# Decoder layer with causal convolution, multiscale pooling, squared-ReLU feed-forward network

A Trainium2 kernel in Tile, and a series of changes to it. Each change is traced through the code, then its result is given.

The kernel keeps all 288 tokens as columns of `xT` and streams weight blocks through the `wraw` and `wspl` pools. There each block is split into a rounded `hi` part and a remainder `lo`, so that every `gemm` takes three F32R products for each `k` and bank. `gemm` pops one weight group from `ready`, accumulates into PSUM tiles of the tags `ac`, `cv` or `ms`, and calls functions given in `between` at chosen `k`. VectorE, ScalarE and GpSimd apply the norms, the gated convolution, the pooling windows and the squared ReLU, and add the results into `xT`. Tracked tile dependences and slot releases order the engines; `chain` with `tc.issue_after` additionally fixes the order of the matmuls from the third convolution into the first feed-forward products.

## The reference

~~~python
import jax, jax.numpy as jnp
from jax import lax
import numpy as np
D_MODEL = 2048
BATCH = 1
SEQ = 256
DEPTH = 1
DEC_BATCH = 8
DEC_SEQ = 4
PAST_LEN = 2048
PAGE_SIZE = 128
D_MIX = D_MODEL
D_CONV = D_MIX // 2
N_CONV_HEADS = 4
D_POOL = D_MIX - D_CONV
N_POOL_GROUPS = 4
POOL_GROUP_W = D_POOL // N_POOL_GROUPS
POOL_WINDOWS = (2, 4, 8, 16)
POOL_MAX = 16
CONV_W = 31
D_FF = 4 * D_MODEL
D_IN = 2 * D_CONV + D_POOL
EPS = 1e-6
kernel_name = "hymba_style_conformer_conv_multiscale_pool_decoder_step"
def rmsnorm(x, g):
    xf = x.astype(jnp.float32)
    y = xf * lax.rsqrt(jnp.mean(xf * xf, axis=-1, keepdims=True) + EPS)
    return (y * g.astype(jnp.float32)).astype(x.dtype)
def layernorm(x, g, b):
    xf = x.astype(jnp.float32)
    mu = jnp.mean(xf, axis=-1, keepdims=True)
    var = jnp.mean(jnp.square(xf - mu), axis=-1, keepdims=True)
    y = (xf - mu) * lax.rsqrt(var + EPS)
    return (y * g.astype(jnp.float32) + b.astype(jnp.float32)).astype(x.dtype)
def depthwise_causal_conv(u_ext, w, b):
    c = u_ext.shape[-1]
    y = lax.conv_general_dilated(
        u_ext, w[:, None, :].astype(u_ext.dtype), window_strides=(1,), padding="VALID",
        dimension_numbers=("NWC", "WIO", "NWC"), feature_group_count=c)
    return y + b
def multiscale_pool(z_ext, pos0):
    bsz, L, _ = z_ext.shape
    H = POOL_MAX - 1
    T = L - H
    zf = z_ext.astype(jnp.float32).reshape(bsz, L, N_POOL_GROUPS, POOL_GROUP_W)
    cs = jnp.concatenate([jnp.zeros_like(zf[:, :1]), jnp.cumsum(zf, axis=1)], axis=1)
    win = jnp.array(POOL_WINDOWS, dtype=jnp.int32)
    hi = H + 1 + jnp.arange(T, dtype=jnp.int32)
    lo = hi[:, None] - win[None, :]
    g_idx = jnp.arange(N_POOL_GROUPS)[None, :]
    s = cs[:, hi] - cs[:, lo, g_idx]
    pos = pos0 + jnp.arange(T, dtype=jnp.int32)
    cnt = jnp.minimum(win[None, :], pos[:, None] + 1).astype(jnp.float32)
    d = s / cnt[None, :, :, None] - zf[:, H:]
    return d.astype(z_ext.dtype)
def trunk_layer(x, hist_conv, hist_pool, pos0, norm1_g, w_in, b_in, conv_w, conv_b,
                ln_g, ln_b, pool_w, pool_scale, w_out, norm2_g, w_ff1, w_ff2):
    bsz, T, _ = x.shape
    h = rmsnorm(x, norm1_g)
    proj = jnp.einsum("btd,de->bte", h, w_in) + b_in
    a, gate, z = proj[..., :D_CONV], proj[..., D_CONV:2 * D_CONV], proj[..., 2 * D_CONV:]
    u = a * jax.nn.sigmoid(gate)
    u_ext = jnp.concatenate([hist_conv.astype(u.dtype), u], axis=1)
    c = jax.nn.silu(layernorm(depthwise_causal_conv(u_ext, conv_w, conv_b), ln_g, ln_b))
    z_ext = jnp.concatenate([hist_pool.astype(z.dtype), z], axis=1)
    d = multiscale_pool(z_ext, pos0)
    p = jnp.einsum("btgc,gce->btge", d, pool_w).reshape(bsz, T, D_POOL) * pool_scale
    mix = jnp.concatenate([c, p], axis=-1)
    x = x + jnp.einsum("btm,md->btd", mix, w_out)
    h2 = rmsnorm(x, norm2_g)
    f = jnp.square(jax.nn.relu(jnp.einsum("btd,df->btf", h2, w_ff1)))
    x = x + jnp.einsum("btf,fd->btd", f, w_ff2)
    return x, u_ext[:, -(CONV_W - 1):], z_ext[:, -(POOL_MAX - 1):]
def setup_inputs(seed: int = 0) -> dict:
    key = jax.random.key(seed)
    ks = jax.random.split(key, 20)
    n = jax.random.normal
    f32 = jnp.float32
    return {
        "x_prompt": n(ks[0], (BATCH, SEQ, D_MODEL), f32),
        "x_sample": n(ks[1], (DEC_BATCH, DEC_SEQ, D_MODEL), f32),
        "state_conv": 0.5 * n(ks[2], (DEPTH, DEC_BATCH, CONV_W - 1, D_CONV), f32),
        "state_pool": n(ks[3], (DEPTH, DEC_BATCH, POOL_MAX - 1, D_POOL), f32),
        "norm1_g": 1.0 + 0.02 * n(ks[4], (DEPTH, D_MODEL), f32),
        "w_in": n(ks[5], (DEPTH, D_MODEL, D_IN), f32) * D_MODEL ** -0.5,
        "b_in": 0.02 * n(ks[6], (DEPTH, D_IN), f32),
        "conv_w": n(ks[7], (DEPTH, CONV_W, D_CONV), f32) * CONV_W ** -0.5,
        "conv_b": 0.02 * n(ks[8], (DEPTH, D_CONV), f32),
        "ln_g": 1.0 + 0.02 * n(ks[9], (DEPTH, D_CONV), f32),
        "ln_b": 0.02 * n(ks[10], (DEPTH, D_CONV), f32),
        "pool_w": n(ks[11], (DEPTH, N_POOL_GROUPS, POOL_GROUP_W, POOL_GROUP_W), f32) * POOL_GROUP_W ** -0.5,
        "pool_scale": 1.0 + 0.1 * n(ks[12], (DEPTH, D_POOL), f32),
        "w_out": n(ks[13], (DEPTH, D_MIX, D_MODEL), f32) * D_MIX ** -0.5,
        "norm2_g": 1.0 + 0.02 * n(ks[14], (DEPTH, D_MODEL), f32),
        "w_ff1": n(ks[15], (DEPTH, D_MODEL, D_FF), f32) * D_MODEL ** -0.5,
        "w_ff2": n(ks[16], (DEPTH, D_FF, D_MODEL), f32) * D_FF ** -0.5,
        "norm_f": 1.0 + 0.02 * n(ks[17], (D_MODEL,), f32),
    }
def reference(x_prompt, x_sample, state_conv, state_pool, norm1_g, w_in, b_in, conv_w, conv_b,
              ln_g, ln_b, pool_w, pool_scale, w_out, norm2_g, w_ff1, w_ff2, norm_f):
    xp, xs = x_prompt, x_sample
    conv_p, pool_p, conv_s, pool_s = [], [], [], []
    zc = jnp.zeros((BATCH, CONV_W - 1, D_CONV), x_prompt.dtype)
    zp = jnp.zeros((BATCH, POOL_MAX - 1, D_POOL), x_prompt.dtype)
    for l in range(DEPTH):
        params = (norm1_g[l], w_in[l], b_in[l], conv_w[l], conv_b[l], ln_g[l], ln_b[l],
                  pool_w[l], pool_scale[l], w_out[l], norm2_g[l], w_ff1[l], w_ff2[l])
        xp, cp, pp = trunk_layer(xp, zc, zp, 0, *params)
        xs, cs_, ps_ = trunk_layer(xs, state_conv[l], state_pool[l], PAST_LEN, *params)
        conv_p.append(cp); pool_p.append(pp); conv_s.append(cs_); pool_s.append(ps_)
    y_prompt = rmsnorm(xp, norm_f)
    y_sample = rmsnorm(xs, norm_f)
    new_conv_prompt = jnp.stack(conv_p, axis=0)
    new_pool_prompt = jnp.stack(pool_p, axis=0)
    new_conv_sample = jnp.stack(conv_s, axis=0)
    new_pool_sample = jnp.stack(pool_s, axis=0)
    return (y_prompt, y_sample, new_conv_prompt, new_pool_prompt, new_conv_sample, new_pool_sample)
_drawn_inputs = setup_inputs
def setup_inputs(seed=0):
    import zlib
    import numpy as np
    out = dict(_drawn_inputs(seed))
    spreads = {}
    factors = {'conv_b': 3.792, 'ln_g': 6.448, 'ln_b': 7.948, 'norm2_g': 3.435, 'norm_f': 2.812}
    for name, (base, spread) in spreads.items():
        noise = np.random.default_rng([zlib.crc32(name.encode()), seed]).standard_normal(out[name].shape)
        drawn = base * np.exp(spread * noise) if base else spread * noise
        out[name] = __import__('jax').numpy.asarray(drawn.astype(out[name].dtype))
    for name, factor in factors.items():
        out[name] = (out[name] * factor).astype(out[name].dtype)
    return out
~~~

## The kernel

This version passes the check below.

~~~python
import itertools
from contextlib import ExitStack, contextmanager, nullcontext
import concourse.bass as bass
import concourse.tile as tile
from concourse import mybir
from concourse._compat import with_exitstack
from concourse.masks import make_identity
F32 = mybir.dt.float32
F32R = mybir.dt.float32r
AF = mybir.ActivationFunctionType
ALU = mybir.AluOpType
AX = mybir.AxisListType
PSUM = bass.MemoryType.PSUM
P = 128
D = 2048
SEQ = 256
NB, NS = 8, 4
T = SEQ + NB * NS
TB = T // 3
DC = DP = 1024
DFF = 8192
CW = 31
CH = CW - 1
PH = 15
POOL_MAX = 16
EPS = 1e-6
KT = D // P
N8 = DC // P
WINDOWS = (2, 4, 8, 16)
FCH = 2048
US = CH + NS
UO = CH + SEQ
UL = UO + NB * US
ZS = PH + NS
ZO = PH + SEQ
ZL = ZO + NB * ZS
LATER = 1000000
GROUPS = (3, 2, 1, 0)
SEQUENCE = [(_s[0], int(_s[1])) for _s in "c0 c1 c2 c3 c4 p3 c5 p2 P3 c6 p1 P2 p0 c7 P1 P0".split()]
TURNS = ("c5", "c7")
def weight_blocks():
    yield "pool_w", 0, (0, P)
    for kind, i in SEQUENCE:
        if kind != "P":
            cols = (i * P, DC + i * P) if kind == "c" else (2 * DC + 2 * i * P, 2 * DC + (2 * i + 1) * P)
            for r in range(0, D, 1024):
                yield "w_in", r, cols
    for r in (DC, 0):
        for c in range(0, D, 256):
            yield "w_out", r, (c, c + P)
    for ch in range(0, DFF, FCH):
        for c in range(ch, ch + FCH, 256):
            for r in range(0, D, 1024):
                yield "w_ff1", r, (c, c + P)
        for c in range(0, D, 256):
            for r in range(ch, ch + FCH, 1024):
                yield "w_ff2", r, (c, c + P)
TURN = "110100" * 4 + "01" * 6 + "1100" * 3
WAYS = {"c2": "GVGV", "c3": "GDGG", "c4": "GDGD", "p3": "GDDG", "c5": "GDGD", "c": "GGGV", "p": "GVVG", "w": "GG", "ff": "VV"}
VEC = (("norm1_g", 16), ("b_in", 24), ("conv_b", 8), ("ln_g", 8), ("ln_b", 8), ("pool_scale", 8), ("norm2_g", 16), ("norm_f", 16))
OFF, NV = {}, 0
for _k, _n in VEC:
    OFF[_k] = NV
    NV += _n
NG = VEC[0][1]
CWO = NV
NV += N8 * CW
@with_exitstack
def trunk_kernel(ctx: ExitStack, tc: tile.TileContext, io):
    nc = tc.nc
    const = ctx.enter_context(tc.tile_pool(name="const", bufs=1))
    rowp = ctx.enter_context(tc.tile_pool(name="rowp", bufs=2))
    wraw = ctx.enter_context(tc.tile_pool(name="wraw", bufs=6))
    wspl = ctx.enter_context(tc.tile_pool(name="wspl", bufs=5))
    actp = ctx.enter_context(tc.tile_pool(name="actp", bufs=8))
    tmpp = ctx.enter_context(tc.tile_pool(name="tmpp", bufs=8))
    prdp = ctx.enter_context(tc.tile_pool(name="prdp", bufs=2))
    acc = ctx.enter_context(tc.tile_pool(name="acc", bufs=2, space=PSUM))
    cvp = ctx.enter_context(tc.tile_pool(name="cvp", bufs=2, space=PSUM))
    msp = ctx.enter_context(tc.tile_pool(name="msp", bufs=1, space=PSUM))
    seen = {}
    def nm(s):
        seen[s] = seen.get(s, 0) + 1
        return f"{s}{seen[s]}"
    @contextmanager
    def later(by=LATER):
        tc.cur_priority += by
        yield
        tc.cur_priority -= by
    def row(name):
        return rowp.tile([P, T], F32, name=nm(name), tag="row")
    def rows(t):
        return t[:, 1:3, :], t[:, 0:4:3, :]
    def act2(name, **kw):
        return rows(actp.tile([P, 4, T], F32R, name=nm(name), **(kw or {"tag": "act"})))
    def tmp(name, n=T, tag="tmp", bufs=2):
        return tmpp.tile([P, n], F32, name=nm(name), tag=tag, bufs=bufs)
    def ms(name):
        return msp.tile([P, 2, 512], F32, name=nm(name), tag="ms")
    def f32(t):
        return t.bitcast(F32)
    def both(r):
        return r[:, None, :T].to_broadcast([P, 2, T])
    def samples(ap, n):
        return ap.rearrange("p (b t) -> p b t", t=n)
    vec = const.tile([P, NV], F32, name="vec")
    xT = const.tile([P, KT, T], F32, name="xT")
    u_all = const.tile([P, N8, UL], F32, name="u_all")
    zp = ctx.enter_context(tc.tile_pool(name="zp", bufs=1))
    z_all = zp.tile([P, N8, ZL], F32, name="z_all", tag="z")
    def v(key, j):
        return vec[:, OFF[key] + j : OFF[key] + j + 1]
    def raw_tile():
        return wraw.tile([P, 4, 256], F32, name=nm("wr"), tag="wr")
    blocks = iter(range(5, io["w"].shape[0]))
    def load():
        src, raw = io["w"][next(blocks)], []
        for h in range(2):
            raw.append((raw_tile(), src[:, 4 * h : 4 * h + 4, :]))
            nc.sync.dma_start(*raw[-1])
        return raw
    def load_pool(g):
        raw, src = raw_tile(), io["w"][0]
        nc.sync.dma_start(raw[:, 0:2, :], src[:, 2 * g : 2 * g + 2, :])
        return raw
    raws = []
    def by_pair(t):
        return t[:].rearrange("p (i k) c -> p i k c", i=2)
    def first_weights(k, n, queue):
        if k % 2 == 0:
            raws.append(by_pair(raw_tile()))
        src = io["w"][1 + k // 8 : 4 + k // 8 : 2].rearrange("b p k c -> p b k c")
        queue.dma_start(raws[k // 2][:, :, k % 2 : k % 2 + n, :], src[:, :, k % 8 : k % 8 + n, :])
    def first_x(k, n):
        nc.sync.dma_start(xT[:, k : k + n, :], io["xT"][:, k : k + n, :])
    FIRST = [(0, 1), (1, 1)] + [(k, 2) for k in range(2, KT, 2)]
    first_weights(0, 1, nc.scalar)
    nc.sync.dma_start(vec[:, 0:NG], io["vec"][:, 0:NG])
    for k, n in FIRST[:6]:
        first_x(k, n)
        if k > 1:
            first_weights(k, n, nc.sync)
    ones = const.tile([P, P], F32, name="ones")
    nc.vector.memset(ones, 1.0 / DC)
    few = const.tile([P, 1], F32, name="few")
    def load_table(func, src):
        nc.scalar.activation(few[: src.shape[0], :], src, func)
    load_table(AF.Sqrt, ones[:, 0:1])
    first_weights(1, 1, nc.scalar)
    warm = ms("warm")
    for j in range(9):
        nc.tensor.matmul(warm[:, 0, 0:P], ones, ones, start=True, stop=True)
    ident = const.tile([TB, TB], F32, name="ident", padded_shape=[TB, TB + 40])
    make_identity(nc, ident)
    rcnt = const.tile([P, 2 * POOL_MAX - 3], F32, name="rcnt")
    for w in WINDOWS:
        for t in range(w - 1):
            nc.gpsimd.memset(rcnt[:, w - 2 + t : w - 1 + t], w / (t + 1))
    nc.gpsimd.memset(u_all[:, :, 0:CH], 0.0)
    means = const.tile([P, P], F32R, name="means")
    nc.vector.tensor_scalar(means, ones, DC / D, None, op0=ALU.mult)
    cst = const.tile([P, 32], F32, name="cst")
    eps, mean_d = cst[:, 0:1], cst[:, 1:2]
    nc.vector.memset(eps, EPS)
    nc.vector.memset(mean_d, 1.0 / D)
    def inverse_root(mean, root, y, out):
        nc.vector.reciprocal(y, root)
        nc.vector.scalar_tensor_tensor(out=root, in0=mean, scalar=EPS, in1=y, op0=ALU.add, op1=ALU.mult)
        nc.vector.scalar_tensor_tensor(out=root, in0=root, scalar=-0.5, in1=y, op0=ALU.mult, op1=ALU.mult)
        nc.vector.scalar_tensor_tensor(out=out, in0=root, scalar=1.5, in1=y, op0=ALU.add, op1=ALU.mult)
    def rsqrt_sums(parts, scale, after=None):
        pq = ms("pt")
        pt = pq[:, 0, :]
        for n, t in enumerate(parts):
            for j in range(3):
                last = mm(pt[:TB, j : j + 1], t[:, j * TB : (j + 1) * TB], ones[:, 0:1], start=n + j == 0, stop=n == len(parts) - 1 and j == 2)
        st = const.tile([TB, 12], F32, name=nm("st"))
        s = [st[:, 3 * j : 3 * j + 3] for j in range(4)]
        nc.vector.tensor_scalar(s[0], pt[:TB, 0:3], scale * DC, EPS, op0=ALU.mult, op1=ALU.add)
        nc.scalar.activation(s[1], s[0], AF.Sqrt)
        if after is not None:
            load_table(after, s[1][:, 0:1])
        nc.vector.reciprocal(s[2], s[1])
        nc.vector.tensor_tensor(s[3], s[2], s[2], op=ALU.mult)
        nc.vector.scalar_tensor_tensor(out=s[3], in0=s[3], scalar=-0.5, in1=s[0], op0=ALU.mult, op1=ALU.mult)
        nc.vector.scalar_tensor_tensor(out=s[2], in0=s[3], scalar=1.5, in1=s[2], op0=ALU.add, op1=ALU.mult)
        return s[2], pq[:, 1, :T], last
    def spread(sums):
        s, pr, _ = sums
        for j in range(3):
            last = mm(pr[:, j * TB : (j + 1) * TB], s[:, j : j + 1].to_broadcast([TB, P]), ident, start=j == 0, stop=j == 2)
        return pr, last
    turns = {}
    def split_part(raw, src, hi, lo, way):
        nc.scalar.copy(hi, raw)
        if way == "D":
            nc.scalar.activation(lo, f32(hi), AF.Copy, scale=-1.0)
            nc.gpsimd.dma_start(lo, src, accum_op=ALU.add)
        elif way == "V":
            nc.vector.tensor_tensor(lo, raw, f32(hi), op=ALU.subtract)
        else:
            for j in range(0, raw.shape[1], 2):
                nc.gpsimd.tensor_tensor(lo[:, j : j + 2, :], raw[:, j : j + 2, :], f32(hi[:, j : j + 2, :]), op=ALU.subtract)
    def spl():
        return [wspl.tile([P, 4, 256], F32R, name=nm("w" + part), tag="w" + part) for part in ("hi", "lo")]
    def columns(hi, lo, k, m):
        return hi[:, k, m * P : (m + 1) * P], lo[:, k, m * P : (m + 1) * P]
    def split(halves, stage="ff"):
        parts = []
        for raw, src in halves:
            turns[stage] = turns.get(stage, -1) + 1
            parts.append(spl())
            ways = WAYS.get(stage) or WAYS[stage[0]]
            split_part(raw, src, *parts[-1], ways[turns[stage] % len(ways)])
        return lambda k, m: columns(*parts[k // 4], k % 4, m)
    chain = []
    def mm(*args, **kw):
        with tc.issue_after(chain[-1]) if chain else nullcontext():
            last = nc.tensor.matmul(*args, **kw)
        if chain:
            chain[0] = last.ins
        return last
    def gemm(banks, rhs, m_outer=False, between={}, classes="", singly=False):
        n = len(rhs)
        gets = ready.pop(0)
        units = [(k, 2) for k in range(0, n, 2)]
        if singly:
            units = [(k, 1) for k in range(n)]
        pairs = [(k, width, m) for k, width in units for m in range(len(banks))]
        if m_outer:
            pairs.sort(key=lambda p: p[2])
        parts = {1: ((0, 0, 0), (0, 0, 1), (0, 1, 0)), 2: ((0, 0, 0), (1, 0, 0), (0, 1, 0), (1, 1, 0), (1, 0, 1), (0, 0, 1))}
        todo, begins = [], {}
        for k, width, m in pairs:
            if m == 0:
                begins[len(todo)] = k
            todo += [(k + d, m, w, x) for d, w, x in parts[width]]
        head = todo[: len(classes)]
        for j, c in enumerate(classes):
            todo[j] = next(p for p in head if (p[0] + p[3]) % 2 == int(c))
            head.remove(todo[j])
        ends = {m: [f(j for j, p in enumerate(todo) if p[1] == m) for f in (min, max)] for m in range(len(banks))}
        for j, (k, m, w, x) in enumerate(todo):
            if begins.get(j) in between:
                between[begins[j]]()
            last = mm(banks[m][:, :T], gets[k // 8](k % 8, m)[w], rhs[k][x], start=j == ends[m][0], stop=j == ends[m][1])
        ready.extend(itertools.islice(weights, 1))
        return last.ins
    def bank2():
        return acc.tile([P, 2, 512], F32, name=nm("ac"), tag="ac")
    def each(bk):
        return [bk[:, m, :] for m in range(2)]
    def halves(x2):
        return [(x2[0][:, m, :], x2[1][:, m, :]) for m in range(2)]
    hx, firsts = [], []
    def first_split(k0, n):
        for k in range(k0, k0 + n):
            if k % 2 == 0:
                hx.extend(halves(act2("hx")))
            hh, hl = hx[k]
            if k == 0:
                nc.vector.tensor_scalar(hh, xT[:, k, :], v("norm1_g", k), None, op0=ALU.mult)
            else:
                nc.scalar.activation(hh, xT[:, k, :], AF.Copy, scale=v("norm1_g", k))
            nc.vector.scalar_tensor_tensor(out=hl, in0=xT[:, k, :], scalar=v("norm1_g", k), in1=f32(hh), op0=ALU.mult, op1=ALU.subtract)
        if k0 % 2 == 0:
            firsts.append([by_pair(t) for t in spl()])
        at = slice(k0 % 2, k0 % 2 + n)
        raw, hi, lo = (t[:, :, at, :] for t in (raws[k0 // 2], *firsts[k0 // 2]))
        split_part(raw, None, hi, lo, "V")
    for j, (k, n) in enumerate(FIRST):
        if j >= 6:
            first_x(k, n)
            first_weights(k, n, nc.sync)
        first_split(k, n)
    nc.sync.dma_start(vec[:, NG:NV], io["vec"][:, NG:NV])
    korder = [2 * g + m for g in GROUPS for m in range(2)]
    def pool_weights(g):
        raw, (hi, lo) = load_pool(g), spl()
        split_part(raw[:, 0:2, :], None, hi[:, 0:2, :], lo[:, 0:2, :], "V")
        return lambda k, m: columns(hi, lo, k, m)
    def weight_groups():
        yield [lambda k, m, h=h: [t[:, m // 2, k % 2, m % 2 * P : (m % 2 + 1) * P] for t in firsts[4 * h + k // 2]] for h in range(2)]
        for kind, i in SEQUENCE[2:]:
            yield [pool_weights(i)] if kind == "P" else [split(load(), f"{kind}{i}") for _ in range(2)]
        for j in range(8):
            get = split(load(), f"w{j}")
            yield [lambda k, m, get=get: get(korder[k], m)]
        a, b = split(load()), split(load())
        yield [lambda k, m: (a, b)[m // 2](k, m % 2)]
        for _ in range(6):
            yield [split(load())]
        for _ in range(2 * DFF // 256):
            yield [split(load()) for _ in range(2)]
    weights = weight_groups()
    ready = [next(weights)]
    scratch = z_all[:].rearrange("p k t -> p (k t)")[:, 0 : 5 * 2 * T].rearrange("p (n k t) -> p n k t", n=5, t=T)
    tot = [scratch[:, 0], scratch[:, 1]]
    def squares():
        nc.scalar.copy(scratch[:, :, :, 0:1], f32(firsts[2][0])[:, 1, 1, 0:10].rearrange("p (n k t) -> p n k t", n=5, t=1))
        for q in range(8):
            xq = xT[:, 2 * q : 2 * q + 2, :]
            a = q // 4
            dst = scratch[:, 2 + q % 3] if q % 4 else tot[a]
            nc.scalar.activation(dst, xq, AF.Square)
            if q % 4:
                nc.vector.tensor_tensor(tot[a], tot[a], dst, op=ALU.add)
        nc.vector.tensor_tensor(tot[0], tot[0], tot[1], op=ALU.add)
        nc.vector.tensor_tensor(tot[0][:, 0, :], tot[0][:, 0, :], tot[0][:, 1, :], op=ALU.add)
        return [tot[0][:, 0, :]]
    rb = row("rb")
    cs, pcs = [], []
    sum_c = tmpp.tile([P, 2, T], F32, name="sum_c", tag="ag2", bufs=2)
    def history(i):
        nc.sync.dma_start(u_all[:, i, UO:UL], io["hist_c"][:, i, :])
    def conv_products(i, **kw):
        history(i)
        banks = each(bank2())
        gemm(banks, hx, **kw)
        return banks
    def conv_pair(i, banks):
        up = u_all[:, i, 0:UO]
        us = samples(u_all[:, i, UO:UL], US)
        ta, gate = [b[:, :T] for b in banks]
        for b in (gate, ta):
            nc.vector.tensor_tensor(b, b, rb, op=ALU.mult)
        tg = tmpp.tile([P, 2, T], F32, name=nm("tg"), tag="ag", bufs=2)[:, 0, :]
        nc.scalar.activation(tg, gate, AF.Sigmoid, bias=v("b_in", 8 + i))
        if i == N8 - 1:
            load_table(AF.Sqrt, tg[:, 0:1])
        for out, a, b in ((up[:, CH:UO], ta[:, :SEQ], tg[:, :SEQ]), (us[:, :, CH:US], samples(ta[:, SEQ:T], NS), samples(tg[:, SEQ:T], NS))):
            nc.vector.scalar_tensor_tensor(out=out, in0=a, scalar=v("b_in", i), in1=b, op0=ALU.add, op1=ALU.mult)
        if i % 2 == 0:
            cs.append(actp.tile([P, 2, T], F32, name=nm("c"), tag="c", bufs=4))
        c = cs[i // 2][:, i % 2, :]
        with later():
            if i % 2 == 0:
                pcs.append(cvp.tile([P, 2, SEQ], F32, name=nm("pc"), tag="cv"))
            pc = pcs[i // 2][:, i % 2, :]
            cwv = vec[:, CWO + i * CW : CWO + (i + 1) * CW]
            nc.scalar.activation(pc, up[:, 0:SEQ], AF.Identity, bias=v("conv_b", i), scale=cwv[:, 0:1])
            for w in range(1, CW):
                dst = pc if w < CW - 1 else c[:, 0:SEQ]
                nc.vector.scalar_tensor_tensor(out=dst, in0=up[:, w : w + SEQ], scalar=cwv[:, w : w + 1], in1=pc, op0=ALU.mult, op1=ALU.add)
            prd = prdp.tile([P, NB, NS, CW + 1], F32, name=nm("prd"), tag="prd")
            nc.scalar.activation(prd[:, :, :, CW], ones[:, 0 : NB * NS].rearrange("p (b t) -> p b t", t=NS), AF.Identity, bias=v("conv_b", i), scale=0.0)
            for t in range(NS):
                nc.gpsimd.tensor_tensor(prd[:, :, t, 0:CW], us[:, :, t : t + CW], cwv[:, None, :].to_broadcast([P, NB, CW]), op=ALU.mult)
            cso = c[:, SEQ:T]
            nc.vector.tensor_reduce(samples(cso, NS), prd, axis=AX.X, op=ALU.add)
            if i % 2 and 1 < i < N8 - 1:
                for m in range(2):
                    nc.gpsimd.tensor_tensor(sum_c[:, m, :], (cs[0] if i == 3 else sum_c)[:, m, :], cs[i // 2][:, m, :], op=ALU.add)
            if i == N8 - 2:
                for part in (sum_c[:, 1, :], c):
                    nc.gpsimd.tensor_tensor(sum_c[:, 0, :], sum_c[:, 0, :], part, op=ALU.add)
    dd = {}
    def pool_group(g):
        nc.sync.dma_start(z_all[:, 2 * g : 2 * g + 2, ZO:ZL], io["hist_p"][:, 2 * g : 2 * g + 2, :])
        bk = bank2()
        gemm(each(bk), hx)
        z = z_all[:, 2 * g : 2 * g + 2, :]
        tz = tmpp.tile([P, 2, T], F32, name=nm("tz"), tag="ag", bufs=2)
        nc.vector.tensor_tensor(tz, bk[:, :, :T], both(rb), op=ALU.mult)
        for m in range(2):
            b_in = v("b_in", 16 + 2 * g + m)
            nc.scalar.activation(z[:, m, PH:ZO], tz[:, m, 0:SEQ], AF.Identity, bias=b_in)
            nc.scalar.activation(samples(z[:, m, ZO:ZL], ZS)[:, :, PH:ZS], samples(tz[:, m, SEQ:T], NS), AF.Identity, bias=b_in)
        s, w = z, 1
        while w < WINDOWS[g]:
            s2 = tmpp.tile([P, 2, ZL], F32, name=nm("s"), tag="s", bufs=2)
            for m in range(2):
                nc.gpsimd.tensor_tensor(s2[:, m, 2 * w - 1 :], s[:, m, 2 * w - 1 :], s[:, m, w - 1 : ZL - w], op=ALU.add)
            s, w = s2, 2 * w
        d = tmpp.tile([P, 2, T], F32, name=nm("d"), tag="ag2", bufs=2)
        first_sums = s[:, :, PH : PH + w - 1]
        nc.gpsimd.tensor_tensor(first_sums, first_sums, rcnt[:, None, w - 2 : 2 * w - 3].to_broadcast([P, 2, w - 1]), op=ALU.mult)
        nc.vector.scalar_tensor_tensor(out=d[:, :, 0:SEQ], in0=s[:, :, PH:ZO], scalar=1.0 / w, in1=z[:, :, PH:ZO], op0=ALU.mult, op1=ALU.subtract)
        news = [x[:, :, ZO:ZL].rearrange("p m (b t) -> p m b t", t=ZS)[:, :, :, PH:] for x in (s, z)]
        for m in range(2):
            nc.gpsimd.tensor_scalar(news[0][:, m], news[0][:, m], 1.0 / w, None, op0=ALU.mult)
            nc.gpsimd.tensor_tensor(samples(d[:, m, SEQ:T], NS), news[0][:, m], news[1][:, m], op=ALU.subtract)
        dh, dl = act2("dx", tag="p", bufs=4)
        nc.scalar.copy(dh, d)
        nc.vector.tensor_tensor(dl, d, f32(dh), op=ALU.subtract)
        dd[g] = dh, dl
    mixp = {}
    def pool_products(g):
        bk = ms("pp")
        gemm(each(bk), halves(dd[g]))
        for m, (mh, ml) in enumerate(halves(dd[g])):
            i = 2 * g + m
            nc.scalar.activation(mh, bk[:, m, :T], AF.Copy, scale=v("pool_scale", i))
            nc.vector.scalar_tensor_tensor(out=ml, in0=bk[:, m, :T], scalar=v("pool_scale", i), in1=f32(mh), op0=ALU.mult, op1=ALU.subtract)
            mixp[i] = (mh, ml)
    for i in range(2):
        history(i)
    diag = []
    pair0 = each(bank2())
    pair1 = [cvp.tile([P, 512], F32, name=nm("ac"), tag="cv") for m in range(2)]
    def first_sums():
        diag.append(rsqrt_sums(squares(), 1.0 / D, AF.Sigmoid))
        return diag[0][2]
    def first_rows():
        pr, last = spread(diag[0])
        nc.scalar.copy(rb, pr)
        return last
    chain.append(gemm(pair0 + pair1, hx, between={15: first_sums}, singly=True))
    third = conv_products(2, between={2: first_rows}, classes="01" * 18 + TURN)
    nc.gpsimd.memset(z_all[:, :, 0:PH], 0.0)
    conv_pair(0, pair0)
    conv_pair(1, pair1)
    conv_pair(2, third)
    for kind, i in SEQUENCE[3:]:
        if kind == "c":
            conv_pair(i, conv_products(i, classes=TURN if f"c{i}" in TURNS else ""))
        elif kind == "p":
            pool_group(i)
        else:
            pool_products(i)
    with later(2 * LATER):
        nc.sync.dma_start(io["u_out"], u_all[:, :, UO - CH : UL])
        nc.sync.dma_start(io["z_out"], z_all[:, :, ZO - PH : ZL])
    norm = {}
    def ln_mean():
        norm["mean"] = ms("pmean")[:, 0, :T]
        mm(norm["mean"], ones, sum_c[:, 0, :], start=True, stop=False)
        return mm(norm["mean"], ones, cs[-1][:, 1, :], start=False, stop=True)
    def ln_sums():
        ssc = None
        for c in cs:
            nc.vector.tensor_tensor(c, c, norm["mean"][:, None, :].to_broadcast([P, 2, T]), op=ALU.subtract)
            q = tmpp.tile([P, 2, T], F32, name=nm("q2"), tag="ag" if ssc is None else "ag2", bufs=2)
            nc.scalar.activation(q, c, AF.Square)
            if ssc is None:
                ssc = q
            else:
                nc.vector.tensor_tensor(ssc, ssc, q, op=ALU.add)
        nc.vector.tensor_tensor(ssc[:, 0, :], ssc[:, 0, :], ssc[:, 1, :], op=ALU.add)
        norm["sums"] = rsqrt_sums([ssc[:, 0, :]], 1.0 / DC, AF.Silu)
        return norm["sums"][2]
    def ln_rows():
        norm["rows"], last = spread(norm["sums"])
        return last
    BETWEEN = {5: {2: ln_mean}, 6: {6: ln_sums}, 7: {2: ln_rows}}
    for g in range(8):
        bk = bank2()
        gemm(each(bk), [mixp[k] for k in korder], between=BETWEEN.get(g, {}), classes=TURN if g == 1 else "")
        x2 = xT[:, 2 * g : 2 * g + 2, :]
        nc.vector.tensor_tensor(x2, x2, bk[:, :, :T], op=ALU.add)
    mixc = []
    for j, c in enumerate(cs):
        n = tmpp.tile([P, 2, T], F32, name=nm("n"), tag="ag", bufs=2)
        nc.vector.tensor_tensor(n, c, norm["rows"][:, None, :].to_broadcast([P, 2, T]), op=ALU.mult)
        for m in range(2):
            i = 2 * j + m
            nc.scalar.activation(n[:, m, :], n[:, m, :], AF.Silu, bias=v("ln_b", i), scale=v("ln_g", i))
        mh, ml = act2("mx")
        nc.scalar.copy(mh, n)
        nc.vector.tensor_tensor(ml, n, f32(mh), op=ALU.subtract)
        mixc += halves((mh, ml))
    x1 = []
    ss2 = row("ss2")
    for g in range(8):
        if g == 0:
            joint = [bank2(), bank2()]
            gemm(each(joint[0]) + each(joint[1]), mixc, classes="01" * 24 + TURN)
        bk = joint[g] if g < 2 else bank2()
        if g > 1:
            gemm(each(bk), mixc)
        x2 = xT[:, 2 * g : 2 * g + 2, :]
        nc.vector.tensor_tensor(x2, x2, bk[:, :, :T], op=ALU.add)
        if g < 4:
            a2 = halves(act2("ax", tag="p", bufs=4))
        elif g < 6:
            if g == 4:
                ax45 = zp.tile([P, N8 * ZL], F32R, name="ax45", tag="z")
                ax45 = ax45[:, 32 : 32 + 8 * T].rearrange("p (g r t) -> p g r t", g=2, r=4)
            a2 = halves(rows(ax45[:, g - 4]))
        else:
            a2 = []
            for m in range(2):
                t2 = actp.tile([P, 2, T], F32R, name=nm("ax"), tag="c", bufs=4)
                a2.append((t2[:, 1 - m, :], t2[:, m, :]))
        for m, (ah, al) in enumerate(a2):
            k = 2 * g + m
            xk = xT[:, k, :]
            nc.scalar.activation(ah, xk, AF.Copy, scale=v("norm2_g", k))
            nc.vector.scalar_tensor_tensor(out=al, in0=xk, scalar=v("norm2_g", k), in1=f32(ah), op0=ALU.mult, op1=ALU.subtract)
            x1.append((ah, al))
            if k == 0:
                nc.scalar.activation(ss2, xk, AF.Square)
            else:
                q2 = tmp("q")
                nc.scalar.activation(q2, xk, AF.Square)
                nc.gpsimd.tensor_tensor(ss2, ss2, q2, op=ALU.add)
    rows2 = []
    def second_rows():
        hl = actp.tile([P, 4, T], F32R, name="hl", tag="act")
        hi, lo = hl[:, 1, :], hl[:, 0, :]
        nc.scalar.copy(hi, ss2)
        nc.vector.tensor_tensor(lo, ss2, f32(hi), op=ALU.subtract)
        bk, r2 = ms("mean2"), row("r2")
        mean, root = bk[:, 0, :T], bk[:, 1, :T]
        mm(mean, means, hi, start=True, stop=False)
        last = mm(mean, means, lo, start=False, stop=True)
        nc.scalar.activation(root, mean, AF.Sqrt, bias=eps)
        inverse_root(mean, root, r2, r2)
        rows2.append(r2)
        return last
    for ch in range(DFF // FCH):
        fx, done = [], []
        for g in range(FCH // 256):
            bk = bank2()
            gemm(each(bk), x1, between={2: second_rows} if ch == 0 and g == 1 else {}, classes="01" * 6 + TURN if ch == 0 and g == 1 else "")
            if ch == 0 and g == 2:
                chain.clear()
            done.append(bk)
            if ch or g:
                for bk in done:
                    t = tmpp.tile([P, 2, T], F32, name=nm("t"), tag="ag", bufs=2)
                    nc.vector.scalar_tensor_tensor(out=t, in0=bk[:, :, :T], scalar=0.0, in1=both(rows2[0]), op0=ALU.max, op1=ALU.mult)
                    f = tmpp.tile([P, 2, T], F32, name=nm("f"), tag="ag2", bufs=2)
                    nc.scalar.activation(f, t, AF.Square)
                    fh, fl = act2("fx")
                    nc.scalar.copy(fh, f)
                    nc.vector.tensor_tensor(fl, f, f32(fh), op=ALU.subtract)
                    fx += halves((fh, fl))
                done = []
        last = ch == DFF // FCH - 1
        for g in range(8):
            bk = bank2()
            banks = each(bk)
            if last and g == 7:
                banks[1] = bank2()[:, 1, :]
            gemm(banks, fx, m_outer=last and g == 7)
            for m in range(2):
                k = 2 * g + m
                xk = xT[:, k, :]
                if last:
                    nc.vector.tensor_tensor(xk, xk, banks[m][:, :T], op=ALU.add)
                    if k == 0:
                        ssf = row("ssf")
                        nc.scalar.activation(ssf, xk, AF.Square)
                    else:
                        qf = tmp("q")
                        nc.scalar.activation(qf, xk, AF.Square)
                        if k < KT - 1:
                            nc.vector.tensor_tensor(ssf, ssf, qf, op=ALU.add)
                    nc.scalar.activation(xk, xk, AF.Copy, scale=v("norm_f", k))
                elif m:
                    x2 = xT[:, 2 * g : 2 * g + 2, :]
                    nc.vector.tensor_tensor(x2, x2, bk[:, :, :T], op=ALU.add)
    ends, again = ms("ends"), cvp.tile([P, 512], F32, name="again", tag="cv")[:, :T]
    sums_f, rows_f = ends[:TB, 0, 0:3], ends[:, 1, :T]
    idle = cvp.tile([P, 512], F32, name="idle", tag="cv")
    for n, (part, busy) in enumerate(((ssf, 3), (qf, 4))):
        for j in range(3):
            last = nc.tensor.matmul(sums_f[:, j : j + 1], part[:, j * TB : (j + 1) * TB], mean_d[:, 0:1], start=n + j == 0, stop=n == 1 and j == 2)
        with tc.issue_after(last.ins):
            for j in range(busy):
                nc.tensor.matmul(idle[:, 0:P], ones, ones, start=True, stop=True)
    root, first, s_f = [cst[:TB, 2 + 3 * j : 5 + 3 * j] for j in range(3)]
    nc.scalar.activation(root, sums_f, AF.Sqrt, bias=eps[:TB, :])
    inverse_root(sums_f, root, first, s_f)
    for spread_f in (rows_f, again):
        for j in range(3):
            nc.tensor.matmul(spread_f[:, j * TB : (j + 1) * TB], s_f[:, j : j + 1].to_broadcast([TB, P]), ident, start=j == 0, stop=j == 2)
    rf = row("rf")
    queues = (nc.sync, nc.scalar)
    def finish(eng, r, pieces):
        for j, (k0, n) in enumerate(pieces):
            xk = xT[:, k0 : k0 + n, :]
            eng.tensor_tensor(xk, xk, r[:, None, :].to_broadcast([P, n, T]), op=ALU.mult)
            queues[j % 2].dma_start(io["yT"][:, k0 : k0 + n, :], xk)
    finish(nc.vector, rows_f, ((0, 1), (1, 1), (2, 2), (4, 2), (6, 3), (9, 3)))
    nc.scalar.copy(rf, again)
    finish(nc.gpsimd, rf, [(k, 1) for k in range(12, KT)])
def kernel(**inputs):
    import numpy as np
    import concourse.bacc as _bacc
    import concourse.tile as _tile
    from concourse import mybir as _mybir
    from concourse.bass_utils import run_bass_kernel_spmd as _run
    a = {k: np.asarray(x) for k, x in inputs.items()}
    def cols(x):
        return x.reshape(-1, P).T
    def history(x, room):
        h = x.shape[1]
        x = np.pad(x, ((0, 0), (0, NS), (0, 0))).reshape(NB, room, N8, P)
        return x.transpose(3, 2, 0, 1).reshape(P, N8, NB * room)
    def block(name, row, cols):
        w = a[name].reshape(-1, a[name].shape[-1])[row : row + 1024]
        w = np.concatenate([w[:, c : c + P] for c in cols], axis=1)
        return w.reshape(8, P, 256).transpose(1, 0, 2)
    conv_w = a["conv_w"][0].reshape(CW, N8, P).transpose(2, 1, 0).reshape(P, N8 * CW)
    x = np.concatenate([a["x_prompt"].reshape(SEQ, D), a["x_sample"].reshape(NB * NS, D)])
    arrays = {
        "vec": np.concatenate([cols(a[k].reshape(-1)) for k, _ in VEC] + [conv_w], axis=1),
        "xT": x.T.reshape(KT, P, T).transpose(1, 0, 2),
        "hist_c": history(a["state_conv"][0], US),
        "hist_p": history(a["state_pool"][0], ZS),
        "w": np.stack([block(*b) for b in weight_blocks()]),
    }
    arrays = {f"in_{k}": np.ascontiguousarray(x) for k, x in arrays.items()}
    outs = {"yT": (P, KT, T), "u_out": (P, N8, UL - UO + CH), "z_out": (P, N8, ZL - ZO + PH)}
    nc = _bacc.Bacc("TRN2", target_bir_lowering=False, num_devices=1)
    io = {k[3:]: nc.dram_tensor(k, x.shape, _mybir.dt.from_np(x.dtype), kind="ExternalInput").ap() for k, x in arrays.items()}
    for k, shape in outs.items():
        io[k] = nc.dram_tensor(f"out_{k}", shape, F32, kind="ExternalOutput").ap()
    with _tile.TileContext(nc, schedule_with_timeline_sim=True) as tc:
        trunk_kernel(tc, io)
    r = _run(nc, [arrays], core_ids=[0]).results[0]
    y = r["out_yT"].transpose(1, 0, 2).reshape(D, T).T
    def state(x, h):
        x = x.transpose(2, 1, 0).reshape(-1, N8 * P)
        return x[None, None, :h], x[h:].reshape(1, NB, h + NS, N8 * P)[:, :, NS:]
    cp, cs = state(r["out_u_out"], CH)
    pp, ps = state(r["out_z_out"], PH)
    return tuple(np.ascontiguousarray(o) for o in (y[:SEQ].reshape(1, SEQ, D), y[SEQ:].reshape(NB, NS, D), cp, pp, cs, ps))
~~~

## The check

Each version is built for the chip and then run in the instruction-level simulator with its race detector on. The run must end, and the outputs must be finite and agree with the reference within bounds. A version can fail by a data race (a PSUM bank conflict among them), a semaphore race, a deadlock, NaN or inf, wrong values, a read of memory that it has not written, or a refusal by the build. The simulator fills memory that was never written with NaN and refuses most reads of bytes that still belong to an earlier tile. Tile gives a tile its slot at its first write; tiles of one tag take their slots in the order in which the code first writes them, while other ready work may be reordered; a deadlock over slots is found when the kernel is built.

## Change 1, to the kernel above

~~~diff
--- before.py
+++ after.py
@@ -240,10 +240,12 @@
             todo[j] = next(p for p in head if (p[0] + p[3]) % 2 == int(c))
             head.remove(todo[j])
         ends = {m: [f(j for j, p in enumerate(todo) if p[1] == m) for f in (min, max)] for m in range(len(banks))}
+        ahead = None
         for j, (k, m, w, x) in enumerate(todo):
             if begins.get(j) in between:
-                between[begins[j]]()
-            last = mm(banks[m][:, :T], gets[k // 8](k % 8, m)[w], rhs[k][x], start=j == ends[m][0], stop=j == ends[m][1])
+                ahead = between[begins[j]]()
+            with tc.issue_after(ahead.ins) if ahead is not None and not chain else nullcontext():
+                last = mm(banks[m][:, :T], gets[k // 8](k % 8, m)[w], rhs[k][x], start=j == ends[m][0], stop=j == ends[m][1])
         ready.extend(itertools.islice(weights, 1))
         return last.ins
     def bank2():
@@ -406,7 +408,7 @@
         nc.scalar.copy(rb, pr)
         return last
     chain.append(gemm(pair0 + pair1, hx, between={15: first_sums}, singly=True))
-    third = conv_products(2, between={2: first_rows}, classes="01" * 18 + TURN)
+    third = conv_products(2, between={4: first_rows}, classes="01" * 15 + TURN)
     nc.gpsimd.memset(z_all[:, :, 0:PH], 0.0)
     conv_pair(0, pair0)
     conv_pair(1, pair1)
~~~

The change moves `first_rows` in the third convolution's `gemm` from `k` = 2 to 4, shortens its `classes`, and, while `chain` is empty, issues the products after a `between` call behind that call's last matmul. Two things are to be checked: whether the reordered head holds a product of the right parity for every character of `classes`, and whether nothing `first_sums` waits for depends on the products now held behind it.

In `conv_products(2, ...)` `hx` has 16 entries and there are two banks, so `todo` holds 8 × 2 × 6 = 96 products and `begins` maps index 24 to `k` = 4. `classes` has 30 + 48 = 78 characters, so `head` is thirteen whole groups of six. With `k` even, `(p[0] + p[3]) % 2` runs 0, 1, 0, 1, 0, 1 over a group, which makes 39 products of each parity. `"01" * 15` asks for 15 of each and `TURN` for 24 of each. Every `next` finds its product, and `ends` is computed after the reordering.

In the first `gemm` `chain` is empty and `first_sums` is called at `k` = 15, so twelve products are held. The matmul ahead of them reads the sums of `squares`, made from `xT`, `scratch` and `firsts[2][0]`. Its `ms` slot is freed by the `warm` matmuls. `firsts[7]` reuses the slot of `firsts[2]`, which is released by the products of `k` = 4 and 5 and by the copy in `squares`. None of these needs the products of `k` = 15, and every later `between` call runs with `chain` filled.

Verdict: it passes the check.

Result: the version passed the check.

## Change 2, to the kernel above

~~~diff
--- before.py
+++ after.py
@@ -130,7 +130,7 @@
         if k % 2 == 0:
             raws.append(by_pair(raw_tile()))
         src = io["w"][1 + k // 8 : 4 + k // 8 : 2].rearrange("b p k c -> p b k c")
-        queue.dma_start(raws[k // 2][:, :, k % 2 : k % 2 + n, :], src[:, :, k % 8 : k % 8 + n, :])
+        queue.dma_start(raws[-1][:, :, k % 2 : k % 2 + n, :], src[:, :, k % 8 : k % 8 + n, :])
     def first_x(k, n):
         nc.sync.dma_start(xT[:, k : k + n, :], io["xT"][:, k : k + n, :])
     FIRST = [(0, 1), (1, 1)] + [(k, 2) for k in range(2, KT, 2)]
~~~

The change makes `first_weights` direct its DMA to the most recently appended entry of `raws` instead of the entry at `k // 2`. Two things are to be checked: whether `raws[-1]` is the tile of `k`'s own pair at every call, in the order the calls are made, and whether every part of `raws[k0 // 2]` that `first_split` reads has been written by the load meant for it.

`raws` grows only when `k` is even. `first_weights(0, 1, nc.scalar)` appends `raws[0]` and fills its `0:1` part. The loop over `FIRST[:6]` then calls `first_weights` for `k` = 2, 4, 6 and 8, so `raws` holds five entries. Only after that loop does `first_weights(1, 1, nc.scalar)` run. For `k` = 1 it appends nothing, so `raws[-1]` is `raws[4]`, the tile of `k` = 8 and 9, and the DMA lands in `raws[4][:, :, 1:2, :]`.

`first_split(1, 1)` sets `at` to `slice(1, 2)` and takes `raws[0][:, :, 1:2, :]`. The only load into `raws[0]` was the one for `k` = 0, so two of the four 256-column rows in every partition were never written. `split_part` reads them in `nc.scalar.copy(hi, raw)`.

There is a second fault: the weights of `k` = 1 also replace those of `k` = 9 in `raws[4]`. That gives only wrong numbers, visible when outputs are compared, while the read of unwritten bytes stops the run when it executes.

Verdict: it reads memory that it has not written, or goes out of bounds.

Result: the version read memory that it had not written, or went out of bounds.

~~~text
RuntimeError: Attempt to read data for sbuf tensor wr1_92 (id: 10) accessed memory that's uninitialized
~~~

## Change 3, on top of change 1

~~~diff
--- before.py
+++ after.py
@@ -288,9 +288,7 @@
         for j in range(8):
             get = split(load(), f"w{j}")
             yield [lambda k, m, get=get: get(korder[k], m)]
-        a, b = split(load()), split(load())
-        yield [lambda k, m: (a, b)[m // 2](k, m % 2)]
-        for _ in range(6):
+        for _ in range(8):
             yield [split(load())]
         for _ in range(2 * DFF // 256):
             yield [split(load()) for _ in range(2)]
@@ -328,8 +326,6 @@
             nc.vector.tensor_tensor(b, b, rb, op=ALU.mult)
         tg = tmpp.tile([P, 2, T], F32, name=nm("tg"), tag="ag", bufs=2)[:, 0, :]
         nc.scalar.activation(tg, gate, AF.Sigmoid, bias=v("b_in", 8 + i))
-        if i == N8 - 1:
-            load_table(AF.Sqrt, tg[:, 0:1])
         for out, a, b in ((up[:, CH:UO], ta[:, :SEQ], tg[:, :SEQ]), (us[:, :, CH:US], samples(ta[:, SEQ:T], NS), samples(tg[:, SEQ:T], NS))):
             nc.vector.scalar_tensor_tensor(out=out, in0=a, scalar=v("b_in", i), in1=b, op0=ALU.add, op1=ALU.mult)
         if i % 2 == 0:
~~~

The change replaces the four-column weight group and six single groups in `weight_groups` with eight single groups, and drops the `load_table(AF.Sqrt, ...)` call from `conv_pair`. Two things are to be checked: whether each entry popped from `ready` serves every `k` and `m` its `gemm` asks for, and whether the `Sqrt` in `rsqrt_sums` runs with its own table active without that call.

The first `w_out` loop pops the eight groups made with `f"w{j}"`, so the `gemm` of `each(joint[0]) + each(joint[1])` pops the next group, which is now `[split(load())]`. That group holds one closure, `lambda k, m: columns(*parts[k // 4], k % 4, m)`, over tiles of shape `[P, 4, 256]`, wide enough for `m` = 0 and 1. Four banks make `m` run to 3. `classes` opens with `"01" * 24`, and each group of six products already alternates 0, 1, so the first 48 products keep their order: six for `m` = 0, six for `m` = 1, and index 12 is `k` = 0, `m` = 2. `columns` then slices `hi[:, 0, 256:384]` from a dimension of 256 while the kernel is being traced.

The other place stays sound. `load_table` writes only `few`, and the Trainium skill's page "ScalarE: Activation LUTs" says that a back-end pass puts a table load before every activation that needs one, so `Sqrt` keeps its table. The slice stops the build.

Verdict: the build refuses it.

Result: the version was refused by the build.

~~~text
IndexError: slice (Some(256), Some(384), None) for dimension 2 is out of range [0, 256] for [128, 4, 256]
  line 465, in trunk_kernel: gemm(each(joint[0]) + each(joint[1]), mixc, classes="01" * 24 + TURN)
  line 248, in gemm: last = mm(banks[m][:, :T], gets[k // 8](k % 8, m)[w], rhs[k][x], start=j == ends[m][0], stop=j == ends[m][1])
  line 215, in <lambda>: return lambda k, m: columns(*parts[k // 4], k % 4, m)
  line 207, in columns: return hi[:, k, m * P : (m + 1) * P], lo[:, k, m * P : (m + 1) * P]
~~~

## Change 4, to the kernel above

~~~diff
--- before.py
+++ after.py
@@ -412,12 +412,15 @@
     conv_pair(1, pair1)
     conv_pair(2, third)
     for kind, i in SEQUENCE[3:]:
+        if (kind, i) == ("P", 1):
+            chain.clear()
         if kind == "c":
-            conv_pair(i, conv_products(i, classes=TURN if f"c{i}" in TURNS else ""))
+            conv_pair(i, conv_products(i, classes=TURN if i == 5 else ""))
         elif kind == "p":
             pool_group(i)
         else:
             pool_products(i)
+    load_table(AF.Sqrt, f32(mixp[1][0])[:, 0:1])
     with later(2 * LATER):
         nc.sync.dma_start(io["u_out"], u_all[:, :, UO - CH : UL])
         nc.sync.dma_start(io["z_out"], z_all[:, :, ZO - PH : ZL])
~~~

The change clears `chain` before `pool_products(1)`, limits `TURN` in the convolution products to `i == 5`, and adds a `Sqrt` table load reading `mixp[1][0]`. Two things are to be checked: whether dependences and slot order alone keep later matmuls, including those of `ln_mean`, `ln_sums` and `ln_rows`, correctly ordered, and whether the values given to `Sqrt` are acceptable to it and its result in `few` reaches no output.

`chain.append` stands only at the first `gemm`, so after the clear `mm` takes `nullcontext()`. `ms` has `bufs=1`, and its tiles are first written in code order: two `"pp"`, then `"pmean"`, then `"pt"`, each after the readers of the one before. `ln_sums` multiplies data from which VectorE has subtracted `"pmean"`, and `ln_rows` reads `s[2]`, computed from those sums. Accesses to one bank of a tile stay in code order, so the `start` at `j` = 0 comes first; by the Trainium skill's page "PSUM — Partial Sum Buffer" it clears the whole bank's bits in the quadrants it writes. The first `w_out` loop reads `mixp` and nothing of `norm`, so no circle closes. Without `TURN`, c7's `ends` still come from `todo`.

Column 0 of `mixp[1][0]` is prompt token 0 in group 0, where `w` = 2. There `s` is `z` + 0, `rcnt` doubles it, and `d` is 2z · 0.5 − z, exactly zero. The products and `pool_scale` keep it zero, which `Sqrt` accepts. `few` appears only as the destination in `load_table`, so no output receives it.

Verdict: it passes the check.

Result: the version passed the check.
